# A change to a kernel

A Trainium2 kernel in raw Bass. Each change is traced through the code before it is run; then its result is given, and at the end why.

## The inputs

From the reference program:

~~~python
D_MODEL = 1024
BATCH = 1
SEQ = 512
DEPTH = 2
GRID_W = 64
HEAD_DIM = 64
QBLK = 128
EPS = 1e-6
NEG_INF = -1e30
ROPE_THETA = 10000.0
A_HEADS = 4
A_WIN_R = 8
A_WIN_C = 16
A_COL_BLK = 16
A_KEY_COLS = 32
B_HEADS = 4
B_KV_HEADS = 2
B_WINDOW = 128
T5_BUCKETS = 32
T5_MAX_DIST = 128
C_HEADS = 4
C_KV_HEADS = 2
D_HEADS = 4
D_Q_LORA = 256
D_KV_LORA = 128
D_NOPE = 64
D_ROPE = 32
D_V = 64
N_BRANCH = 4
BRANCH_W = 256
D_FF = ((8 * D_MODEL + 3 * 256 - 1) // (3 * 256)) * 256
A_W = A_HEADS * HEAD_DIM
B_QW = B_HEADS * HEAD_DIM
B_KVW = B_KV_HEADS * HEAD_DIM
C_QW = C_HEADS * HEAD_DIM
C_KVW = C_KV_HEADS * HEAD_DIM
IN_SPLITS = (A_W, A_W, A_W, B_QW, B_KVW, B_KVW, C_QW, C_KVW, C_KVW,
             D_Q_LORA, D_KV_LORA, D_ROPE, N_BRANCH * D_MODEL)
IN_WIDTH = sum(IN_SPLITS)
kernel_name = 'hybrid_gated_encoder_block'
_drawn_inputs = setup_inputs
def setup_inputs(seed: int = 0) -> dict:
    key = jax.random.key(seed)
    ks = jax.random.split(key, 20)
    f32 = jnp.float32
    def nrm(k, shape, scale):
        return jax.random.normal(k, shape, f32) * scale
    def gain(k, shape):
        return 1.0 + 0.05 * jax.random.normal(k, shape, f32)
    return {
        'x': nrm(ks[0], (BATCH, SEQ, D_MODEL), 1.0),
        'w_in': nrm(ks[1], (DEPTH, D_MODEL, IN_WIDTH), D_MODEL ** -0.5),
        'a_rpb': nrm(ks[2], (DEPTH, A_HEADS, 2 * A_WIN_R - 1, 2 * A_WIN_C - 1), 0.5),
        'b_sink': nrm(ks[3], (DEPTH, B_HEADS), 1.0),
        't5_bias': nrm(ks[4], (T5_BUCKETS, B_HEADS), 0.5),
        'c_q_norm': gain(ks[5], (DEPTH, HEAD_DIM)),
        'c_k_norm': gain(ks[6], (DEPTH, HEAD_DIM)),
        'd_q_norm': gain(ks[7], (DEPTH, D_Q_LORA)),
        'd_kv_norm': gain(ks[8], (DEPTH, D_KV_LORA)),
        'd_w_q_up': nrm(ks[9], (DEPTH, D_Q_LORA, D_HEADS * (D_NOPE + D_ROPE)), D_Q_LORA ** -0.5),
        'd_w_kv_up': nrm(ks[10], (DEPTH, D_KV_LORA, D_HEADS * (D_NOPE + D_V)), D_KV_LORA ** -0.5),
        'w_branch': nrm(ks[11], (DEPTH, N_BRANCH, BRANCH_W, D_MODEL), BRANCH_W ** -0.5),
        'w_out': nrm(ks[12], (DEPTH, D_MODEL, D_MODEL), D_MODEL ** -0.5),
        'ln_pre_mix': gain(ks[13], (DEPTH, D_MODEL)),
        'ln_post_mix': gain(ks[14], (DEPTH, D_MODEL)),
        'ln_pre_ffn': gain(ks[15], (DEPTH, D_MODEL)),
        'ln_post_ffn': gain(ks[16], (DEPTH, D_MODEL)),
        'ffn_w_gu': nrm(ks[17], (DEPTH, D_MODEL, 2 * D_FF), D_MODEL ** -0.5),
        'ffn_w_down': nrm(ks[18], (DEPTH, D_FF, D_MODEL), D_FF ** -0.5),
    }
def setup_inputs(seed=0):
    import zlib
    import numpy as np
    out = dict(_drawn_inputs(seed))
    spreads = {}
    factors = {'b_sink': 8.0, 'c_q_norm': 3.47, 'c_k_norm': 3.959, 'd_q_norm': 2.903}
    for name, (base, spread) in spreads.items():
        noise = np.random.default_rng([zlib.crc32(name.encode()), seed]).standard_normal(out[name].shape)
        drawn = base * np.exp(spread * noise) if base else spread * noise
        out[name] = __import__('jax').numpy.asarray(drawn.astype(out[name].dtype))
    for name, factor in factors.items():
        out[name] = (out[name] * factor).astype(out[name].dtype)
    return out
~~~

## The kernel

This version passes the check below. Parts that the changes do not touch are left out, as marked.

~~~python
from contextlib import ExitStack
import numpy as np
import concourse.bass as bass
from concourse import mybir
ALU = mybir.AluOpType
ACT = mybir.ActivationFunctionType
AX = mybir.AxisListType
F32 = mybir.dt.float32
F32R = mybir.dt.float32r
I32 = mybir.dt.int32
P = 128
DM = 1024
KD = DM // P
S = 512
NT = S // P
L = 2
# ... lines 17 to 20 left out
EPS = 1e-6
NEG = -1e30
QL, KVL, ROPE, DQK = 256, 128, 32, 96
ROPE_THETA = 10000.0
BR = "DABC"
W_IN_AT = dict(Aq=0, Ak=256, Av=512, Bq=768, Bkv=1024, Cq=1280, Ckv=1536, Dlat=1792, gates=2208)
N_LAT = W_IN_AT["gates"] - W_IN_AT["Dlat"]
PIECES = []
for _b in BR:
    PIECES += dict(D=[("Dlat0", 4 * N_LAT), ("Dlat1", 4 * N_LAT), ("gateD0", 2048), ("Dup", 1280), ("gateD1", 2048)],
                   A=[("Aq", 2048), ("Ak", 2048), ("Av", 2048)], B=[("Bq", 2048), ("Bkv", 2048), ("Cq", 2048), ("Ckv", 2048)], C=[])[_b]
# ... lines 32 to 43 left out
QUARTERS = 4
# ... lines 45 to 62 left out
for _b in BR:
    WORK += dict(D=["Dlat2", "Dlat3", "Dlat0"] + [f"Dq{t}" for t in range(NT)] + [f"Dkv{t}" for t in range(NT)],
                 A=["Aq0", "Aq1", "Ak0", "Ak1", "Av0", "Av1"], B=["Bq0", "Bq1", "Bk", "Bv", "Cq0", "Cq1", "Ckv0", "Ckv1"], C=[])[_b]
    WORK += [("score", _b, h, t) for h, t in SCORES[_b]]
WORK_AT = {n: i for i, n in enumerate(WORK)}
N_WORK = len(WORK)
TURN = [("stat", "pre_mix"), ("spread", "pre_mix")]
for _b in BR:
    TURN += dict(D=[("latent", c) for c in range(3)] + [(x, h) for h in range(4) for x in ("Dq", "Dk")],
                 B=["Bv0", "Bv1"], C=[("C", c) for c in range(3)]).get(_b, [])
# ... lines 73 to 75 left out
TURN_AT = {n: i for i, n in enumerate(TURN)}
N_TURN = len(TURN)
LAST_DVE = 5
AHEAD = 3
KEPT0 = dict(post_mix=0, post_ffn=len(OUT_TILES))
N_KEPT = len(OUT_TILES) + len(DOWN_TILES)
SUMMED = [("post_mix", m) for m in range(len(OUT_TILES)) if m not in (KD - 1, len(OUT_TILES) - 1)] + [("post_ffn", m) for m in range(KD - 1)]
SUMMED_AT = {n: i for i, n in enumerate(SUMMED)}
IN0 = dict(pre_mix=0, pre_ffn=2 * KD)
FACTOR = [("pre_mix",), ("post_mix", 0), ("post_mix", 1), ("pre_ffn",), ("post_ffn", 0), ("post_ffn", 1)]
FACTOR_AT = {n: i for i, n in enumerate(FACTOR)}
N_IN_SUM = 4 * (KD - 1)
NORMS = ["pre_mix", "post_mix", "pre_ffn", "post_ffn"]
SPLIT = [("h", "pre_mix", half, d) for half in range(2) for d in range(KD)]
for _b in BR:
    SPLIT += dict(D=[("latent", c) for c in range(3)] + [("V", "D", t) for t in range(NT)]
                  + [(x, h) for h in range(4) for x in ("Dq", "Dk")],
                  A=["Aq0", "Aq1", "Ak0", "Ak1"] + [("V", "A", t) for t in range(NT)],
                  B=["Bq0", "Bq1", "Bk"] + [("V", x, t) for x in "BC" for t in range(NT)],
                  C=[("C", c) for c in range(3)])[_b]
    for _h in range(4):
        SPLIT += [("prob", _b, _h, k) for k in range(NT)]
        SPLIT += [("o", _b, _h // 2)] if _h % 2 else []
SPLIT += [("merged", d) for d in range(KD)] + [("h", "pre_ffn", half, d) for half in range(2) for d in range(KD)]
ACT0 = len(SPLIT)
SPLIT += [("act", j) for j in range(KF)]
SPLIT_AT = {n: i for i, n in enumerate(SPLIT)}
N_SPLIT = len(SPLIT)
COPY = [f"Dlat{t}" for t in range(NT)] + [f"Dq{t}" for t in range(NT)] + [f"Dk{t}" for t in range(NT)] + ["Cq0", "Cq1", "Ckv0", "Ckv1"]
COPY_AT = {n: i for i, n in enumerate(COPY)}
N_COPY = len(COPY)
# ... lines 107 to 113 stand in the diff
    spread = dict(D=3 * (4, 4, 4, 11, 4, 3, 2, 4, 0) + (4, 4, 3, 8, 4, 2, 2, 3, 4),
                  A=(7, 7, 7, 22, 5, 5, 3, 2, 3, 2, 3, 2, 4) + (7, 7, 7, 16, 4, 4, 2, 2, 2, 2, 2, 2, 15),
                  B=(8, 8, 8, 20, 6, 6, 6, 6, 6, 6, 6, 6, 4) + (8, 8, 8, 20, 6, 6, 6, 6, 6, 6, 6, 6, 4),
                  C=(9, 9, 9, 28, 6, 6, 4, 4, 4, 4, 4, 4, 5) + (9, 9, 9, 24, 5, 5, 3, 3, 3, 3, 3, 3, 17))[b]
    points = [start + n for n in GATE_BEFORE[b]]
    for n in spread:
        points.append(points[-1] + n)
    assert points[-1] == end, (b, points[-1], end)
    return [start] + points
GATE_POINTS = {b: gate_points(b) for b in BR}
def gate_point(b, h, n):
    return len(GATE_BEFORE[b]) + (9 * h + n if b == "D" else 13 * (h // 2) + n)
def score_number(b, h, t):
    return 16 * BR.index(b) + SCORES[b].index((h, t))
def gates_after(b, t):
    if b == "C":
# ... lines 130 to 132 left out
    before, now = GATE_POINTS[b][point:point + 2]
# ... lines 134 to 156 left out
def at(l, per_layer, n):
    return l * per_layer + n
def view(ap, dims):
    return bass.AP(tensor=ap.tensor, offset=ap.offset, ap=[list(ap.ap[0])] + [list(d) for d in dims])
def program(nc, stream, x_in, const_in, params_in, rpb_in, t5_in, hot_in, out):
# ... lines 162 to 170 left out
    K = 1024
# ... lines 172 to 177 left out
    Z = 96 * K
# ... lines 179 to 187 left out
    QT, KT = Z + 56 * K, Z + 72 * K
# ... lines 189 to 198 left out
    d_tm = sb("d_tm", [P, NT, 416], F32, QT)
    d_sq = sb("d_sq", [P, NT, 384], F32, QT + 6656)
# ... lines 201 to 213 left out
    V = Z + 88 * K
# ... lines 215 to 227 left out
        return dict(sq=sb(f"sq_{name}", [P, 2, S], F32, offset), sum=sb(f"sum_{name}", [P, S], F32, offset + 4 * K))
    norm_z, norm_h = scratch("z", Z + 16 * K), scratch("h", 32 * K)
    norm_f = dict(sq=sb("sq_f", [P, KD, S], F32, Z + 40 * K), sum=sb("sum_f", [P, S], F32, Z + 56 * K))
# ... lines 231 to 241 left out
    r_in, r_out, r_tmp = tiny[:, 0:24], tiny[:, 24:48], tiny[:, 48:72]
    r_token = tiny[:, 72:76]
# ... lines 244 to 247 left out
    with ExitStack() as ctx:
        def psum(name):
            return ctx.enter_context(nc.psum_tensor(name, [P, 512], F32))
        def sem(name):
            return ctx.enter_context(nc.semaphore(name))
        main = [psum(f"main{i}") for i in range(2)]
        work = [psum(f"work{i}") for i in range(3)]
        turn = [psum(f"turn{i}") for i in range(2)]
# ... lines 256 to 258 left out
        lat_bank = [work[2], pv, work[0], work[1]]
        t5_loaded = sem("t5_loaded")
        loaded = sem("loaded")
# ... lines 262 to 268 left out
        turn_done = sem("turn_done")
# ... lines 270 to 272 left out
        copied = sem("copied")
# ... lines 274 to 277 left out
        tanh_done = sem("tanh_done")
        y_used = sem("y_used")
        merged_done = sem("merged_done")
# ... lines 281 to 286 stand in the diff
        gains_in_place = sem("gains_in_place")
        lat_half = sem("lat_half")
        lat_squared = sem("lat_squared")
        token_ready = sem("token_ready")
# ... lines 291 to 304 left out
        latents = sem("latents")
# ... lines 306 to 378 left out
        def _(pool):
            def split(l, n):
                slot, size = n % SLOTS, PIECES[n][1]
                pool.wait_ge(piece_in[slot], (l * (NP_ // SLOTS) + n // SLOTS + 1) * 16)
                width = size // QUARTERS
                parts = [slice(width * q, width * q + width) for q in range(QUARTERS)]
                for q in range(QUARTERS + 1):
                    if q < QUARTERS:
                        pool.tensor_scalar(w_hi[:, slot, parts[q]], raw[:, slot, parts[q]], 1.0, 0.0, ALU.mult, ALU.add).then_inc(piece_hi, 1)
                    if q:
                        part = parts[q - 1]
                        pool.wait_ge(piece_hi, at(l, QUARTERS * NP_, n * QUARTERS + q))
                        e = pool.tensor_tensor(w_lo[:, slot, part], raw[:, slot, part], w_hi[:, slot, part].bitcast(F32), ALU.subtract)
# ... lines 392 to 397 stand in the diff
                        pool.wait_ge(in_squared, at(l, 4 * KD, IN0[name] + KD * half + d + 1))
                        if d > 1:
                            pool.wait_ge(in_sum, first + d - 1)
                        pool.tensor_tensor(total, sq[:, 0, cols] if d == 1 else total, sq[:, d, cols], ALU.add).then_inc(in_sum, 1)
            for l in range(L):
                for n in range(3):
                    split(l, n)
                input_sum(l, "pre_mix")
# ... lines 406 to 410 left out
                if l == L - 1:
                    for half, tiles in enumerate((range(KD), range(LAST_DVE, KD))):
                        for i, d in enumerate(tiles):
                            pool.wait_ge(scaled, at(l, 4 * KD, 2 * KD + KD * half + i + 1))
                            pool.tensor_tensor(x[:, d, HALVES[half]], x[:, d, HALVES[half]], kept_h[:, d, HALVES[half]], ALU.add).then_inc(x_pool, 1)
        @block.tensor
        def _(pe):
            pe.sem_inc(main_done, 1)
# ... lines 419 to 434 left out
            def wait_work(l, w):
# ... lines 436 to 439 left out
                if n[0] == "score":
                    pe.wait_ge(max_done if banded(n[1]) else exp_done, at(l, 64, score_number(*n[1:]) + 1))
                elif n in FEATURE:
                    pe.wait_ge(feature_done, at(l, len(FEATURE), FEATURE.index(n) + 1))
                elif n[:3] == "Ckv":
                    wait_split(l, ("V", "C", 2 * int(n[3]) + 1))
                elif n in COPY:
                    pe.wait_ge(copied, at(l, N_COPY, COPY_AT[n] + 1))
                elif n[:3] == "Dkv":
                    wait_split(l, ("V", "D", int(n[3])))
                elif n[:2] == "Av":
                    wait_split(l, ("V", "A", 2 * int(n[2]) + 1))
                else:
                    wait_split(l, n)
            def wait_turn(l, t):
# ... lines 455 to 460 left out
                elif n[1] == "pre_ffn":
                    pe.wait_ge(ffn_up, at(l, KF, KF + 2))
                elif n == ("spread", "pre_mix"):
                    pe.wait_ge(mix_factor, at(l, 1, 1))
                elif n[0] == "spread":
                    pe.wait_ge(scaled, at(l, 4 * KD, 2 * KD * (n[1] == "post_ffn") + KD * n[2] + KD))
                elif n in ("Bv0", "Bv1"):
                    wait_split(l, ("V", "B", 2 * int(n[2]) + 1))
                else:
                    wait_split(l, n)
            def mean_square(l, name, half):
                sc, t = scratch_of[name], TURN_AT[("stat", name, half)]
# ... lines 473 to 476 left out
                for tt in (2 * half, 2 * half + 1):
                    pe.matmul(turn[t % 2][:, tt:tt + 1], sc["sum"][:, P * tt:P * tt + P], mean, start=tt == 2 * half, stop=False, skip_group_check=True)
                pe.wait_ge(squared, at(l, N_KEPT, KEPT0[name] + last + 1))
                for tt in (2 * half, 2 * half + 1):
                    mm = pe.matmul(turn[t % 2][:, tt:tt + 1], sc["sq"][:, last % 2, P * tt:P * tt + P], mean, start=False, stop=True, skip_group_check=True)
                mm.then_inc(turn_done, 1)
            def input_square(l, name):
# ... lines 484 to 489 stand in the diff
                mm.then_inc(turn_done, 1)
            def spread(l, *name):
                t = TURN_AT[("spread", *name)]
                wait_turn(l, t)
                pe.wait_ge(factor_done, at(l, len(FACTOR), FACTOR_AT[name] + 1))
                for tt in (2 * name[1], 2 * name[1] + 1) if name[1:] else range(NT):
                    mm = pe.matmul(turn[t % 2][:, P * tt:P * tt + P], view(r_out[:, tt:], [[0, P]]), ident, start=True, stop=True)
                mm.then_inc(turn_done, 1)
            def gate_steps(l, b, point):
                for s in range(*GATE_POINTS[b][point:point + 2]):
                    of, j = BR[s // BRANCH_STEPS], s % BRANCH_STEPS // STEPS
                    k, which = s % STEPS // 3, s % 3
                    m = MAIN_AT[("gate", of, j)]
                    if s % STEPS == 0:
                        wait_main(l, m)
                        if j % 2 == 0:
                            wait_piece(l, PIECE[f"gate{of}{j // 2}"])
                    slot = PIECE[f"gate{of}{j // 2}"] % SLOTS
                    col = 256 * k + P * (j % 2)
                    w = (w_lo if which == 2 else w_hi)[:, slot, col:col + P]
                    mm = pe.matmul(main[m % 2][:, :], w, (h_lo if which == 1 else h_hi)[:, k, :],
                                   start=(s % STEPS == 0), stop=(s % STEPS == STEPS - 1))
                    if s % STEPS == STEPS - 1:
                        mm.then_inc(main_done, 1)
# ... lines 514 to 531 left out
            def turn_tiles(l, name, sources, rows=P):
# ... lines 533 to 536 left out
                mm.then_inc(turn_done, 1)
# ... lines 538 to 549 left out
            def turn_prob(l, b, h, k):
# ... lines 551 to 557 left out
                mm.then_inc(turn_done, 1)
# ... lines 559 to 633 left out
            for l in range(0, L):
                for half in range(2):
                    if l and half:
                        spread(l - 1, "post_ffn", 1)
                        pe.wait_ge(kept_done, l * N_KEPT)
                    for k in range(KD):
                        if half == 0 and k % 4 == 0:
                            wait_piece(l, PIECE[f"Dlat{k // 4}"])
                        wait_split(l, ("h", "pre_mix", half, k))
                        a, slot = N_LAT * (k % 4), k // 4
                        for t in (2 * half, 2 * half + 1):
                            mm = three(lat_bank[t][:, 0:N_LAT],
                                       h_hi[:, k, P * t:P * t + P], h_lo[:, k, P * t:P * t + P],
                                       w_hi[:, slot, a:a + N_LAT], w_lo[:, slot, a:a + N_LAT], k == 0, k == KD - 1)
# ... lines 648 to 653 left out
                gate_steps(l, "D", 0)
                pe.wait_ge(loaded, 16)
                input_square(l, "pre_mix")
                gate_steps(l, "D", 1)
                spread(l, "pre_mix")
                gate_steps(l, "D", 2)
# ... lines 660 to 666 stand in the diff
                    w = WORK_AT[f"Dq{t}"]
                    wait_work(l, w)
                    for j in range(2):
# ... lines 670 to 674 left out
                wait_split(l, ("latent", 2))
                for t in range(NT):
                    w = WORK_AT[f"Dkv{t}"]
# ... lines 678 to 690 stand in the diff
                branch_out(l, "D")
                for name in ("Aq", "Ak"):
                    wait_piece(l, PIECE[name])
# ... lines 694 to 699 left out
                for j in range(2):
                    head_pair(l, "A", j)
                branch_out(l, "A")
# ... lines 703 to 712 left out
                by_token(l, "Cq0", PIECE["Cq"], (0, 1), 0, 256, 256)
                by_token(l, "Cq1", PIECE["Cq"], (2, 3), 0, 256, 256)
# ... lines 715 to 722 left out
                    turn_tiles(l, ("C", j), [c_tm[:, t, P * j:P * j + P] for t in range(NT)])
                branch_out(l, "B")
                wait_split(l, ("C", 2))
# ... lines 726 to 821 left out
        def _(act):
            splits = iter(SPLIT[:ACT0] * L)
            def hi(l, name, dst, src, scale=1.0):
                assert next(splits) == name
                act.activation(dst, src, ACT.Copy, scale=scale).then_inc(hi_done, 1)
            def wait_turn_done(l, name):
                act.wait_ge(turn_done, at(l, N_TURN, TURN_AT[name] + 1))
            def wait_work_done(l, name):
                act.wait_ge(work_done, at(l, N_WORK, WORK_AT[name] + 1))
            copies = iter(COPY * L)
            def copy(l, name, dst, src):
                assert next(copies) == name
                act.activation(dst, src, ACT.Copy).then_inc(copied, 1)
            def keep(l, name, m):
                sc, kept = scratch_of[name], kept_of[name]
                d, cols = (OUT_TILES if name == "post_mix" else DOWN_TILES)[m]
                bank = (main if name == "post_mix" else work)[m % 2]
                act.wait_ge(main_done, at(l, N_MAIN, (WOUT0 if name == "post_mix" else DOWNM0) + m + 2))
                if m >= 2:
                    if (name, m - 2) in SUMMED_AT:
                        act.wait_ge(summed, at(l, len(SUMMED), SUMMED_AT[(name, m - 2)] + 1))
                    else:
                        act.wait_ge(turn_done, at(l, N_TURN, TURN_AT[("stat", name, 0)] + 1))
                act.activation(sc["sq"][:, m % 2, cols], bank[:, cols], ACT.Square).then_inc(squared, 1)
                act.activation(kept[:, d, cols], bank[:, cols], ACT.Copy, scale=param(name, d)).then_inc(kept_done, 1)
            def norm_input(l, name, half, d):
# ... lines 848 to 850 left out
                act.activation(norm_f["sq"][:, d, cols], x[:, d, cols], ACT.Square).then_inc(in_squared, 1)
# ... lines 852 to 857 left out
            def next_input(l, name, half, d, done, banks):
                n, cols = done + KD * half + d + 1, HALVES[half]
                act.wait_ge(x_done, n)
                act.activation(x[:, d, cols], banks[d % 2][:, cols], ACT.Copy).then_inc(x_kept, 1)
                act.wait_ge(x_kept, n)
                norm_input(l, name, half, d)
            def gate_tanh(l, b, point):
                for of, j in gate_tiles(b, point):
                    act.wait_ge(gate_scaled, at(l, 4 * KD, KD * BR.index(of) + j + 1))
                    act.activation(gates_of[of][:, j, :], gates_of[of][:, j, :], ACT.Tanh, scale=0.5).then_inc(tanh_done, 1)
# ... lines 868 to 919 left out
            for l in range(0, L):
                line = rpb_in[bass.ds(l, 1), :]
                act.dma_start(rpb_line, bass.AP(tensor=line.tensor, offset=line.offset, ap=[[0, 16], [1, N_RPB]])).then_inc(rpb_sem, 16)
                if l == 0:
                    act.wait_ge(gains_in_place, 16)
# ... lines 925 to 941 stand in the diff
                act.wait_ge(params_in_place, 16 * l + 16)
                for j in range(3):
                    wait_turn_done(l, ("latent", j))
                    hi(l, ("latent", j), lat_hi[:, j, :], turn[TURN_AT[("latent", j)] % 2][:, :], param("latent", j))
                for t in range(NT):
                    wait_work_done(l, f"Dq{t}")
                    copy(l, f"Dq{t}", dq_tm[:, t, :], work[WORK_AT[f"Dq{t}"] % 3][:, 0:384])
                act.wait_ge(v_clear, at(l, 2, 2))
                for t in range(NT):
                    wait_work_done(l, f"Dkv{t}")
# ... lines 952 to 965 stand in the diff
                def load_offsets(j):
                    for r in range(ROWS):
                        act.dma_start(rpb[16 * r:16 * r + 16, :, :],
                                      bass.AP(tensor=rpb_line.tensor, offset=2 * j * RPB_HEAD + (7 - r) * RPB_ROW + 15,
                                              ap=[[N_RPB - 1, 16], [RPB_HEAD, 2], [1, 512]])).then_inc(rpb_in_place, 16)
                for name, dst, scale in (("Aq", qa_hi, HD ** -0.5), ("Ak", ka_hi, 1.0)):
                    for j in range(2):
                        n = FEATURE.index(f"{name}{j}")
                        act.wait_ge(feature_done, at(l, len(FEATURE), n + 1))
                        hi(l, f"{name}{j}", dst[:, j, :], feature[:, n, :], scale)
# ... lines 976 to 978 left out
                for j in range(2):
                    wait_work_done(l, f"Av{j}")
                    for i in range(2):
                        src = work[WORK_AT[f"Av{j}"] % 3][:, 256 * i:256 * i + 256].rearrange("p (a c d) -> p a c d", a=2, c=2)
                        value_parts(l, "A", 2 * j + i, src, r_token[:, 2 * j + i:2 * j + i + 1])
                act.wait_ge(bias_built, at(l, 4, 2))
                load_offsets(1)
                for j in range(2):
                    head_pair(l, "A", j)
                for j, (name, dst, scale) in enumerate((("Bq0", qa_hi[:, 0, :], HD ** -0.5), ("Bq1", qa_hi[:, 1, :], HD ** -0.5),
# ... lines 989 to 995 left out
                def copy_tiles(name, cols, at_col):
# ... lines 997 to 1001 left out
                    e.then_inc(copied, 1)
                copy_tiles("Cq0", 256, 0)
                copy_tiles("Cq1", 256, 0)
# ... lines 1005 to 1011 left out
                for j in range(3):
                    wait_turn_done(l, ("C", j))
# ... lines 1014 to 1030 left out
                for i in range(0, KF // 2):
                    for s in range(2):
                        act.wait_ge(ffn_scaled, l * KF + 2 * i + s + 3)
                        act.activation(ffn_t[:, s, :], ffn_g[:, s, :], ACT.Tanh, scale=0.5).then_inc(ffn_tanh, 1)
                        act.wait_ge(ffn_full, l * KF + 2 * i + s + 1)
                        act.sem_inc(waited, 1)
                        act.activation(act_hi[:, bass.ds(2 * i + s, 1), :].rearrange("p a s -> p (a s)"), ffn_g[:, s, :],
                                       ACT.Copy).then_inc(hi_done, 1)
# ... lines 1039 to 1049 left out
        def _(dve):
            dve.sem_inc(ffn_scaled, 2)
            dve.sem_inc(ffn_up, 2)
# ... lines 1053 to 1055 left out
            def step(l, ins):
                ins.then_inc(chain, 1)
                steps[0] += 1
                dve.wait_ge(chain, at(l, N_CHAIN, steps[0]))
            splits = iter(SPLIT[:ACT0] * L)
            def lo(l, name, dst, src, part, scale=None, after=None):
# ... lines 1062 to 1065 left out
                else:
                    dve.scalar_tensor_tensor(out=dst, in0=src, scalar=scale, in1=part.bitcast(F32),
                                             op0=ALU.mult, op1=ALU.subtract).then_inc(lo_done, 1)
            def feature_tile(l, name, in_order=False):
                n = FEATURE.index(name)
                dve.wait_ge(work_done, at(l, N_WORK, WORK_AT[name] + 1))
                dst, src, factors = feature[:, n % 4, :], work[WORK_AT[name] % 3][:, :], r_all[:, :]
                if in_order:
                    dst, src, factors = in_sequence(dst), in_blocks(src), in_blocks(factors)
                dve.tensor_tensor(dst, src, factors, ALU.mult).then_inc(feature_done, 1)
            def gate_scale(l, b, point):
                for of, j in gate_tiles(b, point):
                    if j == 0 and of in BR[2:]:
                        dve.wait_ge(y_used, at(l, 4 * KD, KD * BR.index(of)))
                    m = MAIN_AT[("gate", of, j)]
                    dve.wait_ge(main_done, at(l, N_MAIN, m + 2))
                    dve.tensor_tensor(gates_of[of][:, j, :], main[m % 2][:, :], r_all[:, :], ALU.mult).then_inc(gate_scaled, 1)
            def root(l, n, last=None, first=0, at_work=None):
                v, y, t = (r[:, first:first + n] for r in (r_in, r_out, r_tmp))
                if at_work is not None:
                    v, t = at_work[:, first:first + n], at_work[:, 64 + first:64 + first + n]
                step(l, dve.tensor_scalar(y.bitcast(I32), v.bitcast(I32), -0.5, float(0x5F3759DF), ALU.mult, ALU.add))
                for i in range(3):
                    step(l, dve.scalar_tensor_tensor(out=t, in0=v, scalar=-0.5, in1=y, op0=ALU.mult, op1=ALU.mult))
                    step(l, dve.tensor_tensor(t, t, y, ALU.mult))
                    e = dve.scalar_tensor_tensor(out=y, in0=t, scalar=1.5, in1=y, op0=ALU.add, op1=ALU.mult)
                    if i == 2 and last is not None:
                        e.then_inc(last, 1)
                    else:
                        step(l, e)
            def sum_square(l, name, m):
                sc, n = scratch_of[name], SUMMED_AT[(name, m)]
                cols = (OUT_TILES if name == "post_mix" else DOWN_TILES)[m][1]
                dve.wait_ge(squared, at(l, N_KEPT, KEPT0[name] + m + 1))
                if m == 0:
                    dve.tensor_copy(sc["sum"][:, :], sc["sq"][:, 0, :]).then_inc(summed, 1)
# ... lines 1102 to 1113 stand in the diff
                    dve.tensor_copy(r_token, r_out[:, 0:NT]).then_inc(token_ready, 1)
            def factor(l, *name):
                dve.wait_ge(turn_done, at(l, N_TURN, TURN_AT[("spread", *name)] + 1))
                return turn[TURN_AT[("spread", *name)] % 2][:, HALVES[name[1]] if name[1:] else slice(0, S)]
            def first_input():
# ... lines 1119 to 1124 stand in the diff
                def low(d):
                    gain = gain_in[:, then, d:d + 1] if to == "pre_mix" else param(to, d)
                    lo(then, ("h", to, half, d), h_lo[:, d, cols], banks[d % 2][:, cols], h_hi[:, d, cols], gain)
                dve.wait_ge(kept_done, l * N_KEPT + KEPT0[name] + (KD if half == 0 else len(OUT_TILES if name == "post_mix" else DOWN_TILES)))
                for d in range(KD):
                    bank = banks[d % 2][:, cols]
# ... lines 1131 to 1133 left out
                    dve.tensor_tensor(bank, kept[:, d, cols], factor(l, name, half), ALU.mult).then_inc(scaled, 1)
                    dve.wait_ge(scaled, first + d + 1)
                    dve.tensor_tensor(bank, x[:, d, cols], bank, ALU.add).then_inc(x_done, 1)
# ... lines 1137 to 1143 left out
            def last_output(l, half):
# ... lines 1145 to 1147 left out
                for i, d in enumerate(tiles):
                    dve.tensor_tensor(kept_h[:, d, cols], kept_h[:, d, cols], factor(l, "post_ffn", half), ALU.mult).then_inc(scaled, 1)
                    if half and d < LAST_DVE:
                        dve.wait_ge(scaled, first + i + 1)
                        dve.tensor_tensor(x[:, d, cols], x[:, d, cols], kept_h[:, d, cols], ALU.add).then_inc(x_done, 1)
# ... lines 1153 to 1191 left out
            def c_slice(l, i):
                if i == 0:
                    dve.wait_ge(copied, at(l, N_COPY, COPY_AT["Ckv1"] + 1))
# ... lines 1195 to 1231 left out
            def maximum(l, b, h, t):
# ... lines 1233 to 1244 left out
                dve.sem_inc(waited, 1)
# ... lines 1246 to 1248 left out
                dve.tensor_scalar(negmax[:, s:s + 1], maxima[:, s:s + 1], -1.0, None, ALU.mult).then_inc(max_done, 1)
            def normalise(l, b, h, t):
# ... lines 1251 to 1254 left out
                dve.reciprocal(recip[:, s:s + 1], sums[:, s:s + 1]).then_inc(recip_done, 1)
                dve.wait_ge(recip_done, at(l, 64, q + 1))
                dst = prob_tile(b, h, t)[:, 0:n]
                dve.tensor_scalar(dst, dst, recip[:, s:s + 1], None, ALU.mult).then_inc(prob_done, 1)
# ... lines 1259 to 1282 left out
            def head_pair(l, b, j):
# ... lines 1284 to 1305 left out
                gate_scale(l, b, gate_point(b, even, 12))
            def gate_outputs(l, b):
                def merged_lo(d):
                    lo(l, ("merged", d), h_lo[:, d, :], merged[:, d, :], h_hi[:, d, :], 0.5)
                for d in range(KD):
# ... lines 1311 to 1316 left out
                    dve.scalar_tensor_tensor(out=dst, in0=gates_of[b][:, d, :], scalar=1.0, in1=main[m % 2][:, :],
                                             op0=ALU.add, op1=ALU.mult).then_inc(y_used, 1)
                    if b != BR[0]:
                        dve.wait_ge(y_used, at(l, 4 * KD, KD * BR.index(b) + d + 1))
                        dve.tensor_tensor(merged[:, d, :], merged[:, d, :], yt[:, d % 2, :], ALU.add).then_inc(merged_done, 1)
# ... lines 1322 to 1325 left out
            for l in range(0, L):
                steps[0] = 0
                if l == 0:
                    dve.wait_ge(gains_in_place, 16)
# ... lines 1330 to 1352 stand in the diff
                    e = dve.tensor_tensor(kr[i], a1, a2, ALU.mult)
                step(l, e)
                k_out = dk_tm[:, :, :].rearrange("p t (h c) -> p t h c", h=4)
                wide = [view(rope_d[:, i, 0:64], [[16, NT], [0, 4], [1, 16]]) for i in range(4)]
                dve.tensor_tensor(k_out[:, :, :, 64:80], wide[0], wide[1], ALU.subtract)
                dve.tensor_tensor(k_out[:, :, :, 80:96], wide[2], wide[3], ALU.add).then_inc(latents, 1)
                for part in (v_hi, v_lo):
                    dve.memset(part[:, :, :, HD:2 * HD].rearrange("p a b c -> p (a b) c").bitcast(F32), 0.0).then_inc(v_clear, 1)
                for t in range(NT):
                    kv = work[WORK_AT[f"Dkv{t}"] % 3][:, :].rearrange("p (h c) -> p h c", h=4)
                    value_parts(l, "D", t, view(kv[:, :, HD:P], [[2 * P, 2], [P, 2], [1, HD]]))
                dve.wait_ge(copied, at(l, N_COPY, COPY_AT["Dq3"] + 1))
                q = dq_tm[:, :, :].rearrange("p t (h c) -> p t h c", h=4)
                q1, q2 = q[:, :, :, 64:80], q[:, :, :, 80:96]
                wcos, wsin = (view(c(n), [[16, NT], [0, 4], [1, 16]]) for n in ("cosD", "sinD"))
                qr = [rope_d[:, i, :].rearrange("p (t h c) -> p t h c", t=NT, h=4) for i in range(4)]
                for i, (a1, a2) in enumerate(((q1, wcos), (q2, wsin), (q2, wcos), (q1, wsin))):
                    e = dve.tensor_tensor(qr[i], a1, a2, ALU.mult)
# ... lines 1371 to 1381 stand in the diff
                gate_outputs(l, "D")
                for n, (dst, part, scale) in enumerate(((qa_lo[:, 0, :], qa_hi[:, 0, :], HD ** -0.5), (qa_lo[:, 1, :], qa_hi[:, 1, :], HD ** -0.5),
                                                        (ka_lo[:, 0, :], ka_hi[:, 0, :], None), (ka_lo[:, 1, :], ka_hi[:, 1, :], None))):
                    feature_tile(l, FEATURE[n])
                    lo(l, FEATURE[n], dst, feature[:, n, :], part, scale)
# ... lines 1387 to 1389 left out
                for t in range(NT):
                    assert next(splits) == ("V", "A", t)
                    dve.wait_ge(hi_done, at(l, N_SPLIT, SPLIT_AT[("V", "A", t | 1)] + 1))
                    for a in range(2):
                        src = work[WORK_AT[f"Av{t // 2}"] % 3][:, 256 * (t % 2) + P * a:256 * (t % 2) + P * a + P]
                        e = dve.scalar_tensor_tensor(out=value_place(v_lo, "A", t)[:, a], in0=src.rearrange("p (c d) -> p c d", d=HD),
                                                     scalar=r_token[:, t:t + 1], in1=value_place(v_hi, "A", t)[:, a].bitcast(F32),
                                                     op0=ALU.mult, op1=ALU.subtract)
                    e.then_inc(lo_done, 1)
                for j in range(2):
                    head_pair(l, "A", j)
                gate_outputs(l, "A")
                dve.wait_ge(t5_ready, 16 * l + 16)
                for n, (dst, part, scale) in enumerate(((qa_lo[:, 0, :], qa_hi[:, 0, :], HD ** -0.5), (qa_lo[:, 1, :], qa_hi[:, 1, :], HD ** -0.5),
# ... lines 1404 to 1431 left out
                dve.sem_inc(waited, 1)
                for i in range(0, KF // 2):
                    for s in range(2):
# ... lines 1435 to 1438 left out
                        dve.tensor_tensor(ffn_g[:, s, :], gate_bank[:, :], r_ffn[:, :], ALU.mult).then_inc(ffn_scaled, 1)
                        dve.wait_ge(ffn_tanh, n + 1)
                        dve.scalar_tensor_tensor(out=ffn_g[:, s, :], in0=ffn_t[:, s, :], scalar=1.0, in1=ffn_g[:, s, :],
                                                 op0=ALU.add, op1=ALU.mult).then_inc(ffn_gate, 1)
                        dve.wait_ge(ffn_gate, n + 1)
                        dve.wait_ge(main_done, l * N_MAIN + 4 * i + (GUM0 + 2 * s + 3))
                        dve.tensor_tensor(ffn_t[:, s, :], up_bank[:, :], r_ffn[:, :], ALU.mult).then_inc(ffn_up, 1)
                        dve.wait_ge(ffn_up, n + 3)
                        dve.scalar_tensor_tensor(out=ffn_g[:, s, :], in0=ffn_g[:, s, :], scalar=0.5, in1=ffn_t[:, s, :],
                                                 op0=ALU.mult, op1=ALU.mult).then_inc(ffn_full, 1)
# ... lines 1449 to 1462 left out
                dve.sem_inc(chain, N_CHAIN - steps[0])
# ... lines 1464 to 1569 left out
~~~

## The check

Each version is built for the chip and then run in the instruction-level simulator with its race detector on. The run must end, and the outputs must be finite and agree with the reference within bounds. A version can fail by a data race, a semaphore race, a deadlock, NaN or inf, wrong values, a read of memory that it has not written, or a refusal by the build. The simulator fills memory that was never written with NaN and refuses most reads of bytes that still belong to an earlier tile.

## Change 1, to the kernel above

~~~diff
--- before.py
+++ after.py
@@ -107,7 +107,7 @@
 FEATURE = ["Aq0", "Aq1", "Ak0", "Ak1", "Bq0", "Bq1", "Bk", "Bv"]
 STEPS = 3 * KD
 BRANCH_STEPS = KD * STEPS
-GATE_BEFORE = dict(D=[14, 26, 48, 48, 78, 80, 83, 85, 88, 90, 93, 95, 98], A=[0], B=[0], C=[0])
+GATE_BEFORE = dict(D=[4, 19, 27, 36, 48, 78, 80, 83, 85, 88, 90, 93, 95, 98], A=[0], B=[0], C=[0])
 def gate_points(b):
     start = BR.index(b) * BRANCH_STEPS + EARLY * STEPS * (b == "A")
     end = (BR.index(b) + 1) * BRANCH_STEPS + EARLY * STEPS * (b == "D")
@@ -281,6 +281,7 @@
         squared = sem("squared")
         in_squared = sem("in_squared")
         in_sum = sem("in_sum")
+        first_sum = sem("first_sum")
         kept_done = sem("kept_done")
         recip_done = sem("recip_done")
         params_in_place = sem("params_in_place")
@@ -392,6 +393,9 @@
                 e.then_inc(piece_split, 1)
             def input_sum(l, name):
                 for half, cols in enumerate(HALVES):
+                    if (l, name, half) == (0, "pre_mix", 1):
+                        pool.sem_inc(in_sum, KD - 1)
+                        continue
                     first = at(l, N_IN_SUM, (KD - 1) * (2 * (name == "pre_ffn") + half))
                     sq, total = norm_f["sq"], norm_f["sum"][:, cols]
                     for d in range(1, KD):
@@ -484,6 +488,8 @@
                 t = TURN_AT[("stat", name)]
                 wait_turn(l, t)
                 pe.wait_ge(in_sum, at(l, N_IN_SUM, 2 * (KD - 1) * (1 + (name == "pre_ffn"))))
+                if (l, name) == (0, "pre_mix"):
+                    pe.wait_ge(first_sum, KD - 1)
                 for tt in range(NT):
                     mm = pe.matmul(turn[t % 2][:, tt:tt + 1], norm_f["sum"][:, P * tt:P * tt + P], mean,
                                    start=tt == 0, stop=True, skip_group_check=True)
@@ -660,7 +666,9 @@
                 for j in range(3):
                     pe.wait_ge(latents, at(l, 4, 1 if j < 2 else 2))
                     turn_tiles(l, ("latent", j), [d_tm[:, t, P * j:P * j + P] for t in range(NT)])
-                gate_steps(l, "D", 3)
+                    if j == 1:
+                        gate_steps(l, "D", 3)
+                gate_steps(l, "D", 4)
                 n = PIECE["Dup"]
                 wait_piece(l, n)
                 for t in range(NT):
@@ -678,13 +686,13 @@
                     wait_work(l, w)
                     three(work[w % 3][:, :], lat_hi[:, 2, P * t:P * t + P], lat_lo[:, 2, P * t:P * t + P],
                           w_hi[:, n % SLOTS, 768:1280], w_lo[:, n % SLOTS, 768:1280], True, True).then_inc(work_done, 1)
-                gate_steps(l, "D", 4)
+                gate_steps(l, "D", 5)
                 pe.wait_ge(copied, at(l, N_COPY, COPY_AT["Dk3"] + 1))
                 for h in range(4):
                     for i, (name, tm, count) in enumerate((("Dq", dq_tm, 4), ("Dk", dk_tm, 3))):
                         pe.wait_ge(latents, at(l, 4, count))
                         turn_tiles(l, (name, h), [tm[:, t, DQK * h:DQK * h + DQK] for t in range(NT)], DQK)
-                        gate_steps(l, "D", 5 + 2 * h + i)
+                        gate_steps(l, "D", 6 + 2 * h + i)
                 for h in range(4):
                     wait_split(l, ("Dk", h))
                     head(l, "D", h)
@@ -925,17 +933,16 @@
                     first_input()
                 act.wait_ge(t5_sem, 16 * l + 16)
                 act.dma_start(t5_line, bass.AP(tensor=t5_first.tensor, offset=0, ap=[[0, P], [1, 4 * BIAS_X]])).then_inc(t5_sem, 16)
-                act.wait_ge(token_ready, at(l, 1, 1))
                 act.wait_ge(pv_done, at(l, 9, 1))
                 act.wait_ge(work_done, at(l, N_WORK, 3))
                 for t in range(NT):
-                    r = r_token[:, t:t + 1]
-                    act.activation(d_sq[:, t, 0:QL], lat_bank[t][:, 0:QL], ACT.Square, scale=r, accum_out=r_in[:, t:t + 1])
-                    e = act.activation(d_sq[:, t, QL:384], lat_bank[t][:, QL:384], ACT.Square, scale=r, accum_out=r_in[:, NT + t:NT + t + 1])
+                    act.activation(d_sq[:, t, 0:QL], lat_bank[t][:, 0:QL], ACT.Square, accum_out=r_in[:, t:t + 1])
+                    e = act.activation(d_sq[:, t, QL:384], lat_bank[t][:, QL:384], ACT.Square, accum_out=r_in[:, NT + t:NT + t + 1])
                 e.then_inc(lat_squared, 1)
+                act.wait_ge(token_ready, at(l, 1, 1))
                 for t in range(NT):
                     assert next(copies) == f"Dlat{t}"
-                    act.activation(d_tm[:, t, :], lat_bank[t][:, 0:N_LAT], ACT.Copy, scale=r_token[:, t:t + 1]).then_inc(copied, 1)
+                    act.activation(d_tm[:, t, 384:N_LAT], lat_bank[t][:, 384:N_LAT], ACT.Copy, scale=r_token[:, t:t + 1]).then_inc(copied, 1)
                 act.wait_ge(t5_sem, 16 * l + 32)
                 act.dma_start(bias_b[:, :, :], bass.AP(tensor=t5_line.tensor, offset=P - 1,
                                                        ap=[[4 * BIAS_X - 1, P], [BIAS_X, 4], [1, 384]])).then_inc(t5_ready, 16)
@@ -952,14 +959,14 @@
                     kv = work[WORK_AT[f"Dkv{t}"] % 3][:, :].rearrange("p (h c) -> p h c", h=4)
                     copy(l, f"Dk{t}", dk_tm[:, t, :].rearrange("p (h c) -> p h c", h=4)[:, :, 0:HD], kv[:, :, 0:HD])
                     value_parts(l, "D", t, view(kv[:, :, HD:P], [[2 * P, 2], [P, 2], [1, HD]]))
-                for n in range(5):
+                for n in range(6):
                     gate_tanh(l, "D", n)
                 for h in range(4):
                     wait_turn_done(l, ("Dq", h))
                     hi(l, ("Dq", h), qd_hi[0:DQK, h, :], turn[TURN_AT[("Dq", h)] % 2][0:DQK, :], DQK ** -0.5)
                     wait_turn_done(l, ("Dk", h))
                     hi(l, ("Dk", h), kd_hi[0:DQK, h, :], turn[TURN_AT[("Dk", h)] % 2][0:DQK, :])
-                for n in range(5, 13):
+                for n in range(6, 14):
                     gate_tanh(l, "D", n)
                 for h in range(4):
                     head(l, "D", h)
@@ -1102,12 +1109,24 @@
                 else:
                     dve.wait_ge(summed, at(l, len(SUMMED), n))
                     dve.tensor_tensor(sc["sum"][:, cols], sc["sum"][:, cols], sc["sq"][:, m % 2, cols], ALU.add).then_inc(summed, 1)
+            def latent_squares(l, bank):
+                v, square, lat = bank[:, 0:NT], bank[:, 32:32 + NT], bank[:, NT:3 * NT]
+                step(l, dve.reciprocal(square, v))
+                dve.wait_ge(lat_squared, at(l, 1, 1))
+                for i, width in enumerate((QL, KVL)):
+                    e = dve.scalar_tensor_tensor(out=lat[:, NT * i:NT * i + NT], in0=r_in[:, NT * i:NT * i + NT], scalar=1.0 / width,
+                                                 in1=square, op0=ALU.mult, op1=ALU.mult)
+                step(l, e)
+                step(l, dve.tensor_scalar(lat, lat, EPS, None, ALU.add))
             def token_factor(l, *name):
                 t = TURN_AT[("stat", *name)]
                 a, n = (2 * name[1], 2) if name[1:] else (0, NT)
                 dve.wait_ge(turn_done, at(l, N_TURN, t + 1))
                 v = turn[t % 2][:, a:a + n]
                 step(l, dve.tensor_scalar(v, v, EPS, None, ALU.add))
+                if name[0] == "pre_mix":
+                    latent_squares(l, turn[t % 2])
+                    n = 3 * NT
                 root(l, n, factor_done, a, turn[t % 2])
                 if name[0] == "pre_mix":
                     dve.wait_ge(factor_done, at(l, len(FACTOR), 1))
@@ -1119,6 +1138,12 @@
                 for half, cols in enumerate(HALVES):
                     for d in range(KD):
                         lo(0, ("h", "pre_mix", half, d), h_lo[:, d, cols], x[:, d, cols], h_hi[:, d, cols], gain_in[:, 0, d:d + 1])
+                sq, total = norm_f["sq"], norm_f["sum"][:, cols]
+                for d in range(1, KD):
+                    dve.wait_ge(in_squared, KD + d + 1)
+                    if d > 1:
+                        dve.wait_ge(first_sum, d - 1)
+                    dve.tensor_tensor(total, sq[:, 0, cols] if d == 1 else total, sq[:, d, cols], ALU.add).then_inc(first_sum, 1)
             def residual(l, name, half, then, banks):
                 to, cols, kept = "pre_ffn" if then == l else "pre_mix", HALVES[half], kept_of[name]
                 first = at(l, 4 * KD, 2 * KD * (name == "post_ffn") + KD * half)
@@ -1330,23 +1355,21 @@
                     first_input()
                 token_factor(l, "pre_mix")
                 dve.wait_ge(loaded, 16)
-                dve.wait_ge(lat_squared, at(l, 1, 1))
-                dve.wait_ge(turn_done, at(l, N_TURN, TURN_AT[("spread", "pre_mix")] + 1))
-                dve.tensor_scalar(r_in[:, 0:NT], r_in[:, 0:NT], 1.0 / QL, EPS, ALU.mult, ALU.add)
-                step(l, dve.tensor_scalar(r_in[:, NT:2 * NT], r_in[:, NT:2 * NT], 1.0 / KVL, EPS, ALU.mult, ALU.add))
-                root(l, 2 * NT)
+                def scale_latents(a, z, factors):
+                    for t in range(NT):
+                        e = dve.tensor_scalar(d_tm[:, t, a:z], lat_bank[t][:, a:z], r_out[:, t:t + 1], factors[:, t:t + 1], ALU.mult, ALU.mult)
+                    e.then_inc(latents, 1)
+                scale_latents(0, QL, r_out[:, NT:2 * NT])
                 dve.tensor_copy(r_all[:, :], factor(l, "pre_mix")).then_inc(mix_factor, 1)
-                dve.wait_ge(copied, at(l, N_COPY, COPY_AT["Dlat3"] + 1))
-                for i, (lo_c, hi_c) in enumerate(((0, QL), (QL, QL + KVL))):
-                    dve.tensor_tensor(d_tm[:, :, lo_c:hi_c], d_tm[:, :, lo_c:hi_c],
-                                      view(r_out[:, NT * i:], [[1, NT], [0, hi_c - lo_c]]), ALU.mult).then_inc(latents, 1)
+                scale_latents(QL, QL + KVL, r_out[:, 2 * NT:3 * NT])
                 dve.wait_ge(params_in_place, 16 * l + 16)
                 for j in range(3):
                     lo(l, ("latent", j), lat_lo[:, j, :], turn[TURN_AT[("latent", j)] % 2][:, :], lat_hi[:, j, :], param("latent", j))
                 dve.wait_ge(mix_factor, at(l, 1, 1))
-                for n in range(4):
+                for n in range(5):
                     gate_scale(l, "D", n)
                 cos, sin = (c(n).rearrange("p (t c) -> p t c", t=NT) for n in ("cosD", "sinD"))
+                dve.wait_ge(copied, at(l, N_COPY, COPY_AT["Dlat3"] + 1))
                 k1, k2 = d_tm[:, :, 384:400], d_tm[:, :, 400:416]
                 kr = [rope_d[:, i, 0:64].rearrange("p (t c) -> p t c", t=NT) for i in range(4)]
                 for i, (a1, a2) in enumerate(((k1, cos), (k2, sin), (k2, cos), (k1, sin))):
@@ -1371,11 +1394,11 @@
                 step(l, e)
                 dve.tensor_tensor(q1, qr[0], qr[1], ALU.subtract)
                 dve.tensor_tensor(q2, qr[2], qr[3], ALU.add).then_inc(latents, 1)
-                gate_scale(l, "D", 4)
+                gate_scale(l, "D", 5)
                 for h in range(4):
                     lo(l, ("Dq", h), qd_lo[0:DQK, h, :], turn[TURN_AT[("Dq", h)] % 2][0:DQK, :], qd_hi[0:DQK, h, :], DQK ** -0.5)
                     lo(l, ("Dk", h), kd_lo[0:DQK, h, :], turn[TURN_AT[("Dk", h)] % 2][0:DQK, :], kd_hi[0:DQK, h, :])
-                for n in range(5, 13):
+                for n in range(6, 14):
                     gate_scale(l, "D", n)
                 for h in range(4):
                     head(l, "D", h)
~~~

### Trace

1. Hunks in order.
- `GATE_BEFORE["D"]`: thirteen entries become fourteen (4, 19, 27, 36, 48, 78, ...).
- New semaphore `first_sum`.
- Pool `input_sum`: for (0, pre_mix, 1) it only does `sem_inc(in_sum, KD - 1)`.
- PE `input_square`: extra wait on `first_sum` in layer 0.
- PE: `gate_steps(l, "D", 3)` goes inside the latent loop at j == 1, and later indices rise by one.
- ACT: the squares drop `scale=r` and run before `token_ready`. The `Dlat` copy shrinks to columns 384:416 of `lat_bank[t]`.
- ACT and DVE gate ranges become 6 and 14, or 5 on DVE before the rope.
- DVE: new `latent_squares` in the stat bank, and `root` over 12 columns.
- DVE `first_input`: sums half 1 into `sum_f`.
- DVE main body: `scale_latents` reads `lat_bank[t]` directly and writes `d_tm`; the `Dlat3` wait moves to the rope.

2. Gate points. Could a point be skipped or shifted? The start is 0, so the ranges are 0-4, 4-19, 19-27, 27-36, 36-48, 48-78, then as before up to 98. PE calls 0, 1, 2, 3 (at j == 1), 4, 5, then 6 + 2h + i, which reaches 13. `gate_point` starts at `len(GATE_BEFORE[b])`, now 14. DVE scales range(5), then 5, then 6..13; ACT takes range(6), then 6..13. Tile 0 ends at step 24 inside point 2 and tile 1 at 48 inside point 4. Tile 2 begins in point 5 and needs main bank 0, which DVE frees in its range(5). DVE gets there after `latents` 2, which PE does not hold up. The three lists agree.

3. `in_sum` and `first_sum`. Can the wait for 14 pass early? Pool's half 0 gives 7 increments, and its d = 7 trip waits for 6 first. The `sem_inc` of 7 may land before the seventh add completes, but PE's `wait_ge(in_sum, 14)` needs all of them. The next user, pre_ffn, has first = 14 and at d = 2 waits for 15, so it cannot pass early either. DVE gives `first_sum` 1..7 and PE waits for 7, in layer 0 only.
In `first_input`, `cols` after the loop is `HALVES[1]`. The wait `KD + d + 1` is 10 at d = 1 and 16 at d = 7, matching `IN0 + KD*half + d + 1`. Pool and DVE write different columns of `sum_f`. Both counts hold.

4. SBUF overlap. `sum_f` lies at Z+56K..58K and `d_tm` at Z+56K..62.5K; `d_sq` begins at Z+56K+6656, which is Z+62.5K. Do the earlier squares overwrite `sum_f` before PE reads it? They write only `d_sq`, above Z+62.5K, so they do not touch it. All `d_tm` writes come after `token_factor` has waited on `turn_done` for the stat matmul, so the overlap is covered.

5. `latent_squares`. The stat bank has v in columns 0..3, lat in 4..11 and square in 32..35; `root` puts t at 64..75. These do not overlap, and `r_out` is 24 wide for n = 12. Each scalar_tensor_tensor takes one PSUM tensor: `in0=r_in` is SBUF and `square` is PSUM. In `root`, v or t is PSUM and y is SBUF, so the operands are legal. `square` is written before it is read, with a `step` between. The value is raw/width × 1/(ms + EPS) + EPS, which equals the old scaled mean plus EPS.
Then `d_tm` = lat × r × r_latent, as before.
`lat_squared` is incremented by ACT after waits on PE only, so there is no cycle with DVE.

6. `chain`. The old count here was 1 + 9 + 1 + 10 = 21 steps; the new one is 1 + 3 + 9 = 13. The layer ends with `sem_inc(chain, N_CHAIN - steps[0])`, which fills whatever is left, so fewer steps do no harm.

7. `wait_work` for Dq. The entries three back are Dlat2, Dlat3 and Dlat0, which wait on `copied`; this no longer covers DVE's bank reads. Can PE overwrite a latent bank under DVE? PE first passes `pe.wait_ge(latents, at(l, 4, 2))` at j = 2, and that count comes from the last `scale_latents`. DVE executes in order, so all its bank reads are over. The dropped `turn_done` wait for the spread is still inside `factor`. These close.

8. ACT against DVE on the latent banks. ACT now does `act.wait_ge(token_ready, at(l, 1, 1))`, and then for t = 0..3 an ACT.Copy from `lat_bank[t][:, 384:N_LAT]`. DVE issues the `tensor_copy` that increments `token_ready`, passes `wait_ge(loaded, 16)`, and then runs `scale_latents(0, QL, ...)`, reading `lat_bank[t][:, 0:256]` for t = 0..3. A second pass reads 256:384. Does anything order the two engines?
- DVE's `wait_ge(copied, ... "Dlat3")` used to stand before its latent work; it is now below both `scale_latents` calls, just before the rope.
- ACT does not wait on `latents` before its copies.
- `lat_squared` orders only ACT's squares before DVE.

So nothing stands between them. With t = 0 both start on bank work[2] right after `token_ready`, on all 128 partitions; then come pv, work[0] and work[1]. The columns are disjoint and both accesses are reads. The Trainium skill's PSUM page says ScalarE and VectorE accesses to one bank and quadrant at the same time collide, reads against reads included and at different addresses, and that colliding readers mostly get wrong data.

9. Is that kept apart elsewhere in the code? DVE's split for ("V", "A", t) waits on `SPLIT_AT[("V", "A", t | 1)]`: for t = 0 it waits until ACT has also read the other half of the same `Av` bank. The `t | 1` in that wait is needed only to keep two readers off one bank. The latent banks had a single reader after the matmuls, ACT, so they needed none. The new DVE reader has no such wait.

10. Weighing. Gate lists, counts, overlaps, values and waits for PE all close. One fault remains: ACT's copies of columns 384:416 and DVE's `scale_latents` reads share four PSUM banks, unordered, in both layers, and begin from the same event. The only doubt is whether the check counts two reads of one bank as a conflict. The forecast is a PSUM bank conflict, at the first latent bank in layer 0.

Verdict before the run: it fails with a data race (chance of passing: 27 in 100).

### Result

The version failed with a data race.

~~~text
PsumBankConflict: PSUM bank conflict (core 0): Activation READ(work2) and the earlier DVE READ(work2) both use PSUM bank 4, partitions 0-31, and nothing orders them: the earlier instruction is DVE instruction #41 and engine Activation is only synchronized with DVE instructions through #40.
Prior Instruction I-14100 : DVE TensorScalarPtr wait:S[loaded]>=16 out=[dt.float32@d_tm_78_set:[[1664, 128], [1, 256]]] in=[dt.float32@work2_set:[[512, 128], [1, 256]], dt.float32@tiny_101_set+24:[[116, 128], [1, 1]], dt.float32@tiny_101_set+28:[[116, 128], [1, 1]]] op0=AluOpType.mult reverse0=False op1=AluOpType.mult reverse1=False apply_transpose=False is_tensor_scalar_addr=False is_scalar_tensor_tensor=False is_tensor_tensor_scan=False negate_second_output=False 
Current Instruction I-12402 : ACT Activation wait:S[token_ready]>=1 out=[dt.float32@d_tm_78_set+384:[[1664, 128], [1, 32]]] in=[dt.float32@work2_set+384:[[512, 128], [1, 32]], 0, dt.float32@tiny_101_set+72:[[116, 128], [1, 1]], 0] func=ActivationFunctionType.Copy  update:S[copied]++1
~~~

## Trying a fix

Step 8 found this fault. The message's Activation READ(work2) is the `Dlat0` copy of columns 384:416; the earlier DVE READ(work2), instruction #41, is `scale_latents(0, QL, ...)`. DVE needs the matching `copied` count before reading each bank, in both passes.

~~~diff
--- before.py
+++ after.py
@@ -1358,4 +1358,5 @@
                 def scale_latents(a, z, factors):
                     for t in range(NT):
+                        dve.wait_ge(copied, at(l, N_COPY, COPY_AT[f"Dlat{t}"] + 1))
                         e = dve.tensor_scalar(d_tm[:, t, a:z], lat_bank[t][:, a:z], r_out[:, t:t + 1], factors[:, t:t + 1], ALU.mult, ALU.mult)
                     e.then_inc(latents, 1)
~~~

The count t + 1 of the layer orders DVE's read of each bank after ACT's copy, and ACT reads none of these banks again before PE refills them. No cycle arises: ACT's copies need `token_ready`, which DVE increments before `scale_latents`. The second pass and the rope wait are then already satisfied. The remaining risk is a second conflict or an overlap in left-out lines that the first stop hid, so a pass is likely but not certain. Chance of passing: 84 in 100.

The patched version passed the check.

The run bears out the cause: with ACT's copy of each bank ordered before DVE's read, both layers pass; the patched version was not run on a chip. The patch cures the fault and keeps every part of the change. It gives up the overlap of DVE's first read of a bank with ACT's copy from it. Moving the rope's `Dlat3` wait above the first scaling pass would order the same reads, though all at once.

## Why change 1 failed

The check and the Trainium skill's PSUM page go by bank and quadrant, so disjoint columns do not keep two reading engines apart. Before the change ACT alone read these banks after the matmuls, and DVE worked on its copy in SBUF. A run on a chip could go wrong if the accesses met: that page reports `PSUM_COLLISION` and mostly wrong data for such reads (not run for this kernel).

The trace in hindsight. Step 8 decided it: it set ACT's copy beside DVE's `scale_latents` and listed the waits that no longer stood between them. Step 10's doubt, whether two reads of one bank count, is settled by READ against READ in the message.

Step 9's account of the old latent banks holds.

Two steps say "only" too broadly. Step 4's "They write only `d_sq`" omits the `accum_out` columns of `r_in`, and step 5's "after waits on PE only" omits `act.wait_ge(t5_sem, 16 * l + 16)`, which stands before the squares. The patched version keeps both, so neither omission hides a fault. Step 2's "which PE does not hold up" is too broad as well: the second `latents` increment comes after `factor(l, "pre_mix")`, which waits for PE's spread. PE issues that spread before it waits on `latents`, so no cycle follows.

Recounted and holding: 21 and 13 chain steps, waits 10 and 16, the fourteen entries of `GATE_BEFORE["D"]`, the Z+62.5K boundary. Step 9's purpose for the `t | 1` wait is an inference. The values in step 5 are borne out by the patched version, which keeps those lines and passed.

To carry over. When a change makes a second engine read a PSUM bank directly instead of a copy in SBUF, look for a wait that orders it with the first engine's reads of that bank in the same quadrant, even for disjoint columns, and see where the wait on the old copy went.
